# A change to a kernel

A Trainium2 kernel in raw Bass. Each change is traced through the code before it is run; then its result is given, and at the end why.

## The inputs

From the reference program:

~~~python
D_MODEL = 1024
BATCH = 1
SEQ = 256
DEPTH = 2
N_MIXERS = 2
N_HEADS = 16
HEAD_DIM = D_MODEL // N_HEADS
BLOCK_Q = 128
POOL_WINDOWS = (2, 4, 8, 16)
N_POOL_GROUPS = len(POOL_WINDOWS)
POOL_GROUP = D_MODEL // N_POOL_GROUPS
D_FF = 2816
PLE_DIM = 256
EPS = 1e-6
N_MIXERS_2 = 3
HEAD_DIM_2 = 64
N_HEADS_2 = D_MODEL // HEAD_DIM_2
D_FF_2 = 4 * D_MODEL
ROPE_THETA = 10000.0
NORM_EPS = 1e-6
NEG_INF = -1e30
NSA_KV_GROUPS = 4
NSA_CMP_LEN = 32
NSA_CMP_STRIDE = 16
NSA_CMP_HIDDEN = 4 * HEAD_DIM_2
NSA_SEL_LEN = 64
NSA_TOP_N = 16
NSA_WINDOW = 512
NSA_SEL_QBLOCK = 32
NSA_FORCE_BONUS = 1000.0
FOX_QBLOCK = 128
SWA_KV_HEADS = 2
SWA_WINDOW = 128
BAND_QBLOCK = 128
N_LAYERS_A = len(range(0, DEPTH, N_MIXERS_2))
N_LAYERS_B = len(range(1, DEPTH, N_MIXERS_2))
N_LAYERS_C = len(range(2, DEPTH, N_MIXERS_2))
_drawn_inputs = setup_inputs
def setup_inputs(seed=0):
    out = dict(first_inputs(seed))
    for name, value in second_inputs(seed + 1).items():
        if name != "x":
            out[name + "_2"] = value
    return out
def setup_inputs(seed=0):
    import zlib
    import numpy as np
    out = dict(_drawn_inputs(seed))
    spreads = {}
    factors = {'q_norm': 4.208, 'k_norm': 4.619, 'norm_ple': 5.321}
    for name, (base, spread) in spreads.items():
        noise = np.random.default_rng([zlib.crc32(name.encode()), seed]).standard_normal(out[name].shape)
        drawn = base * np.exp(spread * noise) if base else spread * noise
        out[name] = jnp.asarray(drawn.astype(out[name].dtype))
    for name, factor in factors.items():
        out[name] = (out[name] * factor).astype(out[name].dtype)
    return out
~~~

## The kernel

This version passes the check below. Parts that the changes do not touch are left out, as marked.

~~~python
from contextlib import ExitStack
import numpy as np
import concourse.bass as bass
from concourse import mybir
P = 128
TOKENS, DM = 256, 1024
TT = TOKENS // P
KC = DM // P
HEADS, DH = 16, 64
PAIRS = HEADS // 2
SLOT_HEAD = (0, 2, 1, 3)
GROUPS = 4
HG = HEADS // GROUPS
PLE = 256
D_FF, D_MLP = 2816, 4096
FFN_BLOCKS = D_FF // 256
MLP_BLOCKS = D_MLP // 256
HID = 4 * 256 + 8
HC = 2
WINDOWS = (2, 4, 8, 16)
CMP_LEN, CMP_STRIDE = 32, 16
NCMP = (TOKENS - CMP_LEN) // CMP_STRIDE + 1
NWIN = GROUPS * NCMP
CPAD = 32
CMP_HID = 256
EPS = 1e-6
QSCALE = DH ** -0.5
# ... lines 28 to 33 stand in the diff
    ("ffn", FFN_U), ("stick", 16), ("ffn", FFN_U), ("ple", 5),
    ("ffn", FFN_U), ("pool", 6), ("ffn", FFN_U), ("ple", 5),
    ("nsa", 19), ("mlp", MLP_U), ("fox", 17), ("mlp", MLP_U),
]
# ... lines 38 to 55 left out
ACT_AT = 10240
# ... lines 57 to 70 left out
    def __init__(self, nc, ctx, name, free=0):
        self.sem = ctx.enter_context(nc.semaphore(name))
        self.free = free
        self.seen = {}
    def due(self, who, step=1, turn=None):
        v = self.seen.get(who, 0 if who == "pe" else self.free) + step
        self.seen[who] = v
        if turn is not None:
            v = v + turn.i * turn.each[self]
        return self.sem, v
class Turn:
    def __init__(self, i, each, units):
        self.i, self.each, self.units = i, each, units
def network_kernel(nc, stream, x_in, consts_in, cols_in, p_in, count_in, table_in, out):
# ... lines 85 to 89 left out
    for kind, n in stages:
# ... lines 91 to 95 left out
    with ctx:
# ... lines 97 to 101 left out
        hT_hi, hT_lo = sb("hT_hi", KC * TOKENS, f32r), sb("hT_lo", KC * TOKENS, f32r)
        hid_hi, hid_lo = sb("hid_hi", HID, f32r), sb("hid_lo", HID, f32r)
        arena = sb("arena", NARENA)
        sil = sb("sil", TT * 512)
# ... lines 106 to 109 left out
        R = spare[:, 0:TOKENS]
        ps = ctx.enter_context(nc.psum_tensor("ps", [P, 8 * 512], f32))
        def bank(b, a=0, n=512):
            return ps[:, b * 512 + a:b * 512 + a + n]
        def at(off, n):
            return arena[:, off:off + n]
        def f(ap):
            return ap.bitcast(f32)
# ... lines 118 to 126 left out
        HIDK, HIDV = at(NSA_WIN + 1024, 256), at(ACT_AT, 1024)
# ... lines 128 to 140 left out
        def chunk(t, c, n=1):
            return t[:, c * TOKENS:(c + n) * TOKENS]
# ... lines 143 to 158 left out
        def S(name, free=0):
# ... lines 160 to 163 left out
        hi_done, lo_done, unit_used = S("hi_done"), S("lo_done"), S("unit_used")
# ... lines 165 to 167 left out
        hT_full, hT_hi_done, hT_ready = S("hT_full"), S("hT_hi_done"), S("hT_ready")
        gu_full, scaled, silu_done, second_scaled = S("gu_full"), S("scaled"), S("silu_done"), S("second_scaled")
        hid_ready, hid_hi_done, hid_split = S("hid_ready"), S("hid_hi_done"), S("hid_split")
        acc_full = S("acc_full")
        proj_full, proj_free = S("proj_full"), [S("proj_free0", 3), S("proj_free1", 3)]
# ... lines 173 to 190 left out
        split = {"act": 0, "dve": 0}
        blocks_done = {"pe": 0, "act": 0, "dve": 0}
# ... lines 193 to 217 left out
        def _(pe):
            me = "pe"
            def unit_ready(u, t=None):
                pe.wait_ge(lo_done.sem, u + 1 + (t.i * t.units if t else 0))
# ... lines 222 to 225 left out
            def columns(us, fresh=False, mid={}, own=None):
                per = KC // len(us)
                b0 = 2 * (blocks_done[me] % 3) if own is None else own
                blocks_done[me] += 1
                for tok in range(TT):
                    free = proj_free[tok].due(me)
# ... lines 232 to 249 left out
            def tile3(dst, u, a, b_hi, b_lo, start, stop):
                return three(dst, unit_cols(w_hi, u, a, P), unit_cols(w_lo, u, a, P), b_hi, b_lo, start, stop)
            def half(b0, m):
                return bank(b0 + m // 2, (m % 2) * TOKENS, TOKENS)
            def up(us, b0, tiles, full, fresh, t=None, mid={}):
                per = KC // len(us)
                for k in range(KC):
                    if k in mid:
                        mid[k]()
                    u = us[k // per]
                    if k % per == 0:
                        unit_ready(u, t)
                    if fresh:
                        pe.wait_ge(*hT_ready.due(me))
                    for m in range(tiles):
                        mm = tile3(half(b0, m), u, ((k % per) * tiles + m) * P, chunk(hT_hi, k), chunk(hT_lo, k),
                                   k == 0 and m % 2 == 0, k == KC - 1)
                        if full and (k, m) == (KC - 1, 1):
# ... lines 268 to 277 stand in the diff
                        mm = tile3(half(4, m), v, ((k % 4) * 4 + m % 4) * P, chunk(hT_hi, k), chunk(hT_lo, k),
                                   k == 0 and m % 2 == 0, k == KC - 1)
                        if (k, m) in ((4, 0), (KC - 1, 4), (KC - 1, 6), (KC - 1, 7)):
                            mm.then_inc(unit_used.sem, 1)
                        elif k == KC - 1 and m % 2 == 1:
                            mm.then_inc(acc_full.sem, 1)
            def sum_squares(pairs, b):
                for p in pairs:
                    pe.wait_ge(*squares_ready.due(me))
                    for c in (2 * p, 2 * p + 1):
                        for tok in range(TT):
                            mm = nc.tensor.matmul(bank(b, tok * P, P), at(SQUARES + c * TOKENS + tok * P, P), K("ones"),
                                                  start=c + tok == 0, stop=c == KC - 1, skip_group_check=True)
                if pairs[-1] == 3:
                    mm.then_inc(sums_full.sem, 1)
            def spread(b):
                pe.wait_ge(*rstd_ready.due(me))
                for tok in range(TT):
                    mm = nc.tensor.matmul(bank(b, TOKENS + tok * P, P), rstd[:, tok:tok + 1].broadcast_to((P, P)), ident, start=True, stop=True, skip_group_check=True)
                mm.then_inc(rstd_full.sem, 1)
            def sums(s):
                if s:
                    pe.wait_ge(x_ready.sem, 4 * s)
                else:
                    pe.wait_ge(const_in.sem, 16)
                squares_ready.due(me, 4)
                pe.wait_ge(*squares_added.due(me))
                for tok in range(TT):
                    mm = nc.tensor.matmul(bank(7, tok * P, P), at(SQUARES + tok * P, P), K("ones"), start=tok == 0, stop=True, skip_group_check=True)
                mm.then_inc(sums_full.sem, 1)
# ... lines 308 to 350 stand in the diff
                for tok in range(TT):
                    pe.wait_ge(*proj_free[tok].due(me))
                up(us, b0, 4, proj_full, fresh, None, mid)
            def head(off, h, a=0, n=TOKENS):
# ... lines 355 to 358 left out
            def stick(s, u0):
# ... lines 360 to 430 left out
            def softmax_attention(jobs, q_of, k_of, v_of, prologue, v_ready=None):
                heads_before = hT_ready.seen[me]
                def scores(n):
# ... lines 434 to 445 left out
                    one = br != "fox"
# ... lines 447 to 476 left out
                def weighted(n):
                    g, br = jobs[n]
                    first = n == 0 or jobs[n - 1][0] != g
                    last = n == len(jobs) - 1 or jobs[n + 1][0] != g
# ... lines 481 to 497 left out
                    if last:
                        mm.then_inc(hT_full.sem, 1)
                prologue(scores)
                for n in range(len(jobs)):
                    transposed(n)
                    if n + 2 < len(jobs):
# ... lines 504 to 513 stand in the diff
                    mm = nc.tensor.transpose(bank(6, tok * HEADS, HEADS), MINUS_C[0:HEADS, tok * P:(tok + 1) * P], ident[0:HEADS, 0:HEADS])
                mm.then_inc(c_full.sem, 1)
                pe.wait_ge(*slot_split.due(me))
                for tok in range(TT):
                    pe.wait_ge(*proj_free[tok].due("pe_all", 12))
                pe.wait_ge(*c_taken.due(me))
                def v_ready():
                    for tok in range(TT):
                        pe.wait_ge(*proj_free[tok].due("pe_all"))
                def prologue(scores):
                    scores(0)
                    columns([u0 + 11, u0 + 12], mid={2: lambda: scores(1)}, own=6)
# ... lines 526 to 532 stand in the diff
            def cmp_keys(g):
                return arena[rows_of(g * HG), CMP_K:CMP_K + P]
            def nsa(s, u0):
                def rot(banks):
                    for b in range(TT):
                        pe.wait_ge(*proj_free[b].due("pe_rot"))
# ... lines 539 to 603 left out
                    scores(1)
                    compress()
                softmax_attention(
                    NSA_JOBS, lambda h, a, n: arena[rows_of(h), QT + (h // (2 * HG) * HG + h % HG) * TOKENS + a:][:, 0:n],
# ... lines 608 to 614 stand in the diff
                rstd_ready.due(me)
                columns([u0 + 2, u0 + 3])
                ub = u0 + 4
                unit_ready(ub)
                for tok in range(TT):
                    proj_free[tok].due("pe_u", 6)
                for c in range(KC):
                    if c % 4 == 0:
                        for tok in range(TT):
                            pe.wait_ge(*proj_free[tok].due("pe_u"))
# ... lines 625 to 635 left out
                for g in range(4):
# ... lines 637 to 641 left out
                    mm.then_inc((acc_full if g < 3 else unit_used).sem, 1)
            def ple(s, u0):
# ... lines 644 to 647 left out
                pe.wait_ge(rstd_read.sem, norm_of[s] + 1 - sum(kind in ("stick", "pool") for kind, _ in stages[:s]))
                for m in range(KC):
                    for c in range(2):
                        mm = tile3(half(4, m), u0 + 4, c * DM + m * P, chunk(hid_hi, c), chunk(hid_lo, c),
                                   c == 0 and m % 2 == 0, c == 1)
# ... lines 653 to 666 stand in the diff
            def split_to(n, t=None):
                n = min(n, units_total)
                while split[me] < n:
                    u = split[me]
                    split[me] += 1
                    more = t.i * t.units if t else 0
                    act.wait_ge(raw_in[u % RAW].sem, 16 * (u // RAW + 1) + (t.i * (16 * t.units // RAW) if t else 0))
                    if u >= RING:
                        act.wait_ge(unit_used.sem, u - RING + 1 + more)
                    r = u % RAW
                    nc.scalar.activation(unit_cols(w_hi, u, 0, UNIT), raw[:, r * UNIT:(r + 1) * UNIT], ACT.Copy).then_inc(hi_done.sem, 1)
            def step(ins):
                ins.then_inc(act_step.sem, 1)
                act.wait_ge(*act_step.due(me))
            def prepare(s):
                if s and stages[s - 1][0] == "ple":
                    act.wait_ge(unit_used.sem, starts[s] - 1)
                for b in range(4):
# ... lines 685 to 689 left out
                    for c in (2 * b, 2 * b + 1):
                        nc.scalar.activation(chunk(hT_hi, c), xs(c), ACT.Copy, scale=C("gains", s * KC + c, 1)).then_inc(hT_hi_done.sem, 1)
                    nc.scalar.activation(at(SQUARES + b * 512, 512), xs(2 * b, 2), ACT.Square).then_inc(squares_ready.sem, 1)
            def square_acc(end):
                for b in range(4):
                    if b < 3:
                        act.wait_ge(*acc_full.due(me))
                    else:
# ... lines 698 to 739 stand in the diff
                blocks_done[me] += 1
                nc.scalar.activation(dst, src if parts == 1 else src.rearrange("p (s d) -> p s d", s=parts), ACT.Copy, scale=rstd[:, 0:1]).then_inc(proj_free[0].sem, 1)
            def transposed_high(n):
                act.wait_ge(*hT_full.due(me))
                nc.scalar.activation(chunk(hT_hi, 2 * n, 2), bank(6 + n % 2), ACT.Copy).then_inc(hT_hi_done.sem, 1)
            def stick(s, u0):
# ... lines 746 to 843 left out
            def nsa(s, u0):
# ... lines 845 to 869 left out
                for fc in range(2):
                    ins = nc.scalar.activation(HIDK[:, fc * P:(fc + 1) * P].rearrange("p (g c) -> p g c", g=GROUPS)[:, :, 0:NCMP],
# ... lines 872 to 875 left out
            def pool(s, u0):
                act.wait_ge(rstd_ready.sem, norm_of[s] + 1)
                for b in range(2):
                    b0 = 2 * (blocks_done[me] % 3)
# ... lines 880 to 891 left out
            def ple(s, u0):
# ... lines 893 to 900 left out
            nc.scalar.activation(q_gain8, C("q_gain"), ACT.Copy, scale=QSCALE).then_inc(proj_free[0].sem, 3)
            for s, ((kind, n), u0) in enumerate(zip(stages, starts)):
                if kind == "ple":
                    act.wait_ge(*row_in.due(me, 16))
                    act.wait_ge(unit_used.sem, u0 - 1)
                    nc.scalar.activation(chunk(hid_hi, 0, 2), at(9216, 512), ACT.Copy).then_inc(p_hi_done.sem, 1)
                prepare(s)
                if s == 0:
                    act.wait_ge(const_in.sem, 16)
                    nc.scalar.activation(hid_hi[:, HID - 8:HID], ident[:, 0:8], ACT.Copy)
# ... lines 911 to 922 stand in the diff
                    acc_full.due(me, 3)
                if kind == "pool":
                    row_in.due(me, 16)
        @block.vector
        def _(dve):
            me = "dve"
            def split_to(n, t=None):
                n = min(n, units_total)
                while split[me] < n:
                    u = split[me]
                    split[me] += 1
                    dve.wait_ge(hi_done.sem, u + 1 + (t.i * t.units if t else 0))
                    r = u % RAW
                    nc.vector.tensor_tensor(unit_cols(w_lo, u, 0, UNIT), raw[:, r * UNIT:(r + 1) * UNIT], f(unit_cols(w_hi, u, 0, UNIT)),
                                            ALU.subtract).then_inc(lo_done.sem, 1)
            def step(ins):
                ins.then_inc(dve_step.sem, 1)
                dve.wait_ge(*dve_step.due(me))
            def low(s, pair):
                for c in (2 * pair, 2 * pair + 1):
                    dve.wait_ge(*hT_hi_done.due(me))
                    nc.vector.scalar_tensor_tensor(chunk(hT_lo, c), xs(c), C("gains", s * KC + c, 1), f(chunk(hT_hi, c)), ALU.mult, ALU.subtract).then_inc(hT_ready.sem, 1)
            def mean_square(b):
                dve.wait_ge(*sums_full.due(me))
                nc.vector.tensor_scalar(var, ps[:, b * 512:b * 512 + TT * P:P], 1.0 / DM, EPS, ALU.mult, ALU.add).then_inc(var_ready.sem, 1)
            def take_rstd(b):
                dve.wait_ge(*rstd_full.due(me))
                nc.vector.tensor_copy(R, bank(b, TOKENS, TOKENS)).then_inc(rstd_read.sem, 1)
                dve.wait_ge(*rstd_read.due(me))
            def by_token(n):
                return R.unsqueeze(1).broadcast_to((P, n, TOKENS))
            def chunked(ap):
                return ap.rearrange("p (c t) -> p c t", t=TOKENS)
            def times_rstd(dst, src, scale=None):
# ... lines 957 to 985 stand in the diff
                    h = HC if last else 0
# ... lines 987 to 1011 stand in the diff
                if kind in POST:
                    mean_square(3)
                    acc_full.due(me, 3)
                    take_rstd(3)
                    def normed_pair(b):
                        for c in (2 * b, 2 * b + 1):
                            ins = nc.vector.scalar_tensor_tensor(at(c * TOKENS, TOKENS), bank(4 + b, (c % 2) * TOKENS, TOKENS), C("post_gains", post * KC + c, 1), R,
                                                                 ALU.mult, ALU.mult)
                        ins.then_inc(normed.sem, 1)
# ... lines 1021 to 1039 left out
                for b in range(4):
# ... lines 1041 to 1045 left out
                    if kind == "ple":
                        dve.wait_ge(*sg_ready.due(me))
                        step(nc.vector.tensor_tensor(at(b * 512, 512), at(b * 512, 512), acc, ALU.mult))
                        ins = nc.vector.tensor_tensor(xb, xb, at(b * 512, 512), ALU.add)
                    elif kind == "ffn":
                        ins = nc.vector.scalar_tensor_tensor(xb, acc, 0.5, xb, ALU.mult, ALU.add)
                    elif kind == "stick":
                        ins = nc.vector.tensor_tensor(xb, acc, xb, ALU.add)
                    else:
                        for c in (2 * b, 2 * b + 1):
                            ins = nc.vector.scalar_tensor_tensor(xs(c), bank(4 + b, (c % 2) * TOKENS, TOKENS), C("pool_scale", c, 1), xs(c), ALU.mult, ALU.add)
# ... lines 1057 to 1068 left out
            def evacuate_t(dsts, done, scale=None):
                b0 = 2 * (blocks_done[me] % 3)
# ... lines 1071 to 1135 left out
            def softmax_attention(jobs, gates=None, early=(), spare={}):
# ... lines 1137 to 1139 left out
                def masked_scores(n):
# ... lines 1141 to 1144 left out
                    if br == "cmp":
                        S = at(s0, 256)
# ... lines 1147 to 1149 left out
                        for t in range(TT):
                            ins = nc.vector.tensor_tensor(s4[:, t], c4[:, t], m3[:, t].unsqueeze(1).broadcast_to((P, HG, CPAD)), ALU.add)
# ... lines 1152 to 1158 left out
                    if br != "fox":
                        nc.vector.tensor_tensor(sA, ps[:, b0 * 512:(b0 + 2) * 512].rearrange("p (h k) -> p h k", h=HG),
                                                K("mask").unsqueeze(1).broadcast_to((P, HG, 2 * P)), ALU.add)
                        ins = nc.vector.tensor_tensor(sB, bank(b0 + 2).rearrange("p (h k) -> p h k", h=HG),
                                                      K("mask", P, P).unsqueeze(1).broadcast_to((P, HG, P)), ALU.add)
                    else:
                        for s in range(HG):
                            h = HG * g + SLOT_HEAD[s]
                            nc.vector.scalar_tensor_tensor(sA[:, s], ps[:, b0 * 512 + s * 256:b0 * 512 + (s + 1) * 256], cq[:, HEADS + h:HEADS + h + 1], K("mask"), ALU.add, ALU.add)
                            ins = nc.vector.scalar_tensor_tensor(sB[:, s], bank(b0 + 2, s * P, P), cq[:, h:h + 1], K("mask", P, P), ALU.add, ALU.add)
# ... lines 1169 to 1172 left out
                def weights(n):
# ... lines 1174 to 1180 left out
                    ins = nc.vector.reciprocal(coef, total)
                    if br != "fox":
                        step(ins)
                        ins = nc.vector.tensor_tensor(c3, c3, gates[:, :, HG * g:HG * (g + 1), ("cmp", "slc", "win").index(br)], ALU.mult)
# ... lines 1185 to 1200 left out
                for n in range(len(jobs) + 1):
                    if n < len(jobs):
                        dve.wait_ge(*t_full.due(me))
                        if jobs[n][1] != "cmp":
                            nc.vector.tensor_copy(at(ACT_AT, 512), bank(5)).then_inc(tB_done.sem, 1)
                    if n + 1 < len(jobs):
                        weights(n + 1)
                    if n == len(jobs) or n and jobs[n][0] != jobs[n - 1][0]:
                        transposed_low(jobs[n - 1][0])
                    if n + 2 < len(jobs):
                        masked_scores(n + 2)
                    if n in spare:
                        split_to(spare[n])
            def fox(s, u0):
# ... lines 1215 to 1221 stand in the diff
                step(nc.vector.scalar_tensor_tensor(LOGF, LOGF, 0.0, LOG1P, ALU.min, ALU.subtract))
                nc.vector.tensor_tensor_scan(MINUS_C, K("ones")[:, 0:1].broadcast_to((P, TOKENS)), LOGF, 0.0, ALU.mult, ALU.subtract).then_inc(c_ready.sem, 1)
                dve.wait_ge(*c_ready.due(me))
                nc.vector.tensor_tensor(SLOT_C.rearrange("p (s t) -> p s t", s=HG), MINUS_C.unsqueeze(1).broadcast_to((P, HG, TOKENS)),
                                        K("in_slot").unsqueeze(2).broadcast_to((P, HG, TOKENS)), ALU.mult).then_inc(slot_c.sem, 1)
                dve.wait_ge(*slot_hi.due(me))
                nc.vector.tensor_tensor(SLOT_LO, SLOT_C, f(SLOT_HI), ALU.subtract).then_inc(slot_split.sem, 1)
# ... lines 1229 to 1235 left out
                nc.vector.tensor_scalar(cq, bank(6, 0, 2 * HEADS), -1.0, None, ALU.mult).then_inc(c_taken.sem, 1)
# ... lines 1237 to 1240 left out
            def nsa(s, u0):
# ... lines 1242 to 1286 left out
                def hidden_values():
# ... lines 1288 to 1290 left out
                    for fc in range(2):
                        dst = HIDV[:, fc * 512:(fc + 1) * 512].rearrange("p (g r c) -> p g r c", g=GROUPS, r=HG)
                        for g in range(GROUPS):
                            ins = nc.vector.tensor_copy(dst[:, g, :, 0:NCMP], bank(7, fc * 64 + g * NCMP, NCMP).unsqueeze(1).broadcast_to((P, HG, NCMP)))
# ... lines 1295 to 1306 left out
            def pool(s, u0):
# ... lines 1308 to 1310 left out
                for b in range(2):
                    b0 = 2 * (blocks_done[me] % 3)
# ... lines 1313 to 1332 left out
            def ple(s, u0):
# ... lines 1334 to 1336 left out
                for q in range(4):
                    if q % 2 == 0:
                        dve.wait_ge(*gu_full.due(me))
                    else:
                        dve.wait_ge(unit_used.sem, u0 + 1 + q)
                    times_rstd(at(q * 512, 512), bank(q)).then_inc(scaled.sem, 1)
                    if q == 1:
                        split_to(u0 + 7)
            nc.vector.memset(nhalf, -0.5).then_inc(proj_free[1].sem, 3)
# ... lines 1346 to 1349 left out
                dve.wait_ge(x_in_done[i].sem, 16)
                low(0, 2 * i)
                low(0, 2 * i + 1)
            dve.wait_ge(const_in.sem, 16)
# ... lines 1354 to 1365 stand in the diff
                    nc.vector.tensor_tensor(chunk(hid_lo, 0, 2), at(9216, 512), f(chunk(hid_hi, 0, 2)), ALU.subtract).then_inc(p_ready.sem, 1)
                add_to_x(s, kind, u0 + n, posts)
                posts += kind in POST
        @block.gpsimd
        def _(pool):
            me = "pool"
            def step(ins):
                ins.then_inc(pool_step.sem, 1)
# ... lines 1374 to 1393 left out
            def nsa():
# ... lines 1395 to 1405 left out
                def windows(kv, sig):
                    pool.wait_ge(*sig.due(me, 2))
                    half = CMP_LEN // 2
                    pos = C("cmp_pos", kv * half, half).unsqueeze(2).broadcast_to((P, half, NCMP))
                    for g in range(GROUPS):
# ... lines 1411 to 1414 left out
                        ins = nc.gpsimd.tensor_tensor(dst[:, q:half], src[:, 0:CMP_STRIDE:2, 1:NCMP + 1], pos[:, q:half], ALU.add)
# ... lines 1416 to 1466 left out
                        second_tile_weights(NSA_JOBS if kind == "nsa" else FOX_JOBS)
# ... lines 1468 to 1476 left out
def chunks(w):
    k, n = w.shape[0] // P, w.shape[1]
    return w.reshape(k, P, n).transpose(1, 0, 2).reshape(P, k * n)
def as_units(a):
    n = -(-a.shape[1] // UNIT)
    if a.shape[1] != n * UNIT:
        a = np.concatenate([a, np.zeros((P, n * UNIT - a.shape[1]), a.dtype)], axis=1)
    return [a[:, i * UNIT:(i + 1) * UNIT] for i in range(n)]
def interleave(up, down):
    out = list(up[0])
    for j in range(1, len(up)):
        out += up[j] + down[j - 1]
    return out + down[-1]
def ffn_units(gu, down):
    up = [as_units(chunks(np.concatenate([gu[:, 256 * j:256 * (j + 1)], gu[:, D_FF + 256 * j:D_FF + 256 * (j + 1)]], axis=1)))
# ... lines 1492 to 1499 stand in the diff
def band():
    out = np.zeros((TT, P, len(WINDOWS), TOKENS), np.float32)
    t = np.arange(TOKENS)
    for i, w in enumerate(WINDOWS):
        full = ((t[:, None] <= t[None, :]) & (t[:, None] > t[None, :] - w)).astype(np.float32)
# ... lines 1505 to 1527 left out
def nsa_tables():
# ... lines 1529 to 1532 left out
    first = (i % DH < 32)[:, None]
# ... lines 1534 to 1555 left out
def kernel(**inputs):
# ... lines 1557 to 1559 left out
    units = []
# ... lines 1561 to 1570 left out
    q, kc, vc, ks, vs, kw, vw = np.split(w[:, :2560], [1024 + 256 * i for i in range(6)], axis=1)
    q = q.reshape(DM, 2, 2, HG, DH).transpose(0, 1, 3, 2, 4).reshape(DM, DM)
    units += block_units(np.concatenate([kc, ks, kw, vc, q, vs, vw], axis=1), range(5))
    units += as_units(chunks(np.concatenate([w[:, 2560:], np.zeros((DM, P - 3 * HEADS), np.float32)], axis=1)))
    for kv in range(2):
# ... lines 1576 to 1582 stand in the diff
    arrays = {
        "weights": np.stack(units),
        "x": np.ascontiguousarray(v["x"][0].T.reshape(KC, P, TOKENS).transpose(1, 0, 2).reshape(P, KC * TOKENS)),
        "constants": constants(),
# ... lines 1587 to 1597 left out
~~~

## The check

Each version is built for the chip and then run in the instruction-level simulator with its race detector on. The run must end, and the outputs must be finite and agree with the reference within bounds. A version can fail by a data race, a semaphore race, a deadlock, NaN or inf, wrong values, a read of memory that it has not written, or a refusal by the build. The simulator fills memory that was never written with NaN and refuses most reads of bytes that still belong to an earlier tile.

## Change 1, to the kernel above

~~~diff
--- before.py
+++ after.py
@@ -28,6 +28,7 @@
 NEG = -1e30
 UNIT = 2048
 RAW, RING = 3, 6
+MLP_TURN, MLP_TURNS = 6, 2
 FFN_U = 3 * FFN_BLOCKS
 MLP_U = 2 * MLP_BLOCKS
 STAGES = [
@@ -268,10 +269,12 @@
                             mm.then_inc(full.sem, 1)
                     if k % per == per - 1:
                         mm.then_inc(unit_used.sem, 1)
-            def project(u):
+            def project(u, squares=False):
                 pe.wait_ge(*hT_ready.due(me, GROUPS))
                 for k in range(KC):
                     for m in range(KC):
+                        if squares and k == KC - 1 and m in (4, 6):
+                            sum_squares([m // 2 - 2], 3)
                         v = u + 2 * (m // 4) + k // 4
                         if m % 4 == 0 and k % 4 == 0:
                             unit_ready(v)
@@ -308,43 +311,63 @@
             def post_norm(first):
                 sum_squares(range(first, 4), 3)
                 spread(3)
-            def mlp(s, u0, blocks, ups, banks, turns, per_turn):
-                step = ups + 1
-                def down(u, first, last, t=None):
-                    h = HC if last else 0
-                    unit_ready(u, t)
-                    pe.wait_ge(*hid_split.due(me, turn=t))
-                    for b in range(4):
-                        if last and b == 3 and ups == 1:
-                            sum_squares([0], 3)
-                        for c in range(HC):
-                            for m in (2 * b, 2 * b + 1):
-                                mm = tile3(half(4, m), u, c * DM + m * P, chunk(hid_hi, h + c), chunk(hid_lo, h + c),
-                                           first and c == 0 and m % 2 == 0, last and c == HC - 1)
-                        if b == 3:
+            def down(u, h, first, last, t=None, squares=False):
+                unit_ready(u, t)
+                pe.wait_ge(*hid_split.due(me, turn=t))
+                for b in range(4):
+                    if squares and b == 3:
+                        sum_squares([0], 3)
+                    for c in range(HC):
+                        for m in (2 * b, 2 * b + 1):
+                            if squares and b == 3 and c == 1:
+                                sum_squares([m - 5], 3)
+                            mm = tile3(half(4, m), u, c * DM + m * P, chunk(hid_hi, h + c), chunk(hid_lo, h + c),
+                                       first and c == 0 and m % 2 == 0, last and c == HC - 1)
+                    if b == 3:
+                        mm.then_inc(unit_used.sem, 1)
+                    elif last:
+                        mm.then_inc(acc_full.sem, 1)
+            def ffn(s, u0):
+                def one(j, u, t=None, mid={}):
+                    up([u, u + 1], 2 * (j % 2), 4, gu_full, j == 0, t, mid)
+                    if j:
+                        down(u + 2, 0, j == 1, False, t)
+                one(0, u0, mid={6: lambda: sums(s)})
+                one(1, u0 + 2, mid={2: lambda: spread(7)})
+                u = u0 + 5
+                with pe.Fori(0, 4) as i:
+                    t = Turn(i, {hid_split: 2}, 6)
+                    for b in range(2):
+                        one(2 + b, u + 3 * b, t)
+                hid_split.due(me, 2 * 3)
+                u += 24
+                one(FFN_BLOCKS - 1, u)
+                down(u + 3, HC, False, True)
+            def mlp(s, u0):
+                for k in range(KC):
+                    if k == 0:
+                        unit_ready(u0 + 1)
+                    pe.wait_ge(*hT_ready.due(me))
+                    for j in range(2):
+                        for m in range(2):
+                            mm = tile3(half(j, m), u0 + j, (2 * k + m) * P, chunk(hT_hi, k), chunk(hT_lo, k), k == 0 and m == 0, k == KC - 1)
+                        if k == KC - 1:
                             mm.then_inc(unit_used.sem, 1)
-                        elif last:
-                            mm.then_inc(acc_full.sem, 1)
-                def one(j, u, t=None, mid={}):
-                    up(list(range(u, u + ups)), ups * (j % banks), 2 * ups, gu_full if ups == 2 else None, j == 0, t, mid)
-                    if j:
-                        down(u + ups, j == 1, False, t)
-                norm = {6: lambda: sums(s)}, {2: lambda: spread(7)}
-                if ups == 1:
-                    norm = {}, {1: lambda: sums(s), 4: lambda: spread(7)}
-                one(0, u0, mid=norm[0])
-                one(1, u0 + ups, mid=norm[1])
-                u = u0 + ups + step
-                with pe.Fori(0, turns) as i:
-                    t = Turn(i, {hid_split: per_turn}, per_turn * step)
-                    for b in range(per_turn):
-                        one(2 + b, u + b * step, t)
-                hid_split.due(me, per_turn * (turns - 1))
-                u += turns * per_turn * step
-                for j in range(2 + turns * per_turn, blocks):
-                    one(j, u)
-                    u += step
-                down(u, False, True)
+                sums(s)
+                up([u0 + 2], 2, 2, None, False, mid={5: lambda: spread(7)})
+                down(u0 + 3, 0, True, False)
+                u = u0 + 4
+                with pe.Fori(0, MLP_TURNS) as i:
+                    t = Turn(i, {hid_split: MLP_TURN}, 2 * MLP_TURN)
+                    for b in range(MLP_TURN):
+                        up([u + 2 * b], b % 3, 2, None, False, t)
+                        down(u + 2 * b + 1, (b + 1) % 2 * HC, False, False, t)
+                hid_split.due(me, MLP_TURN * (MLP_TURNS - 1))
+                u += 2 * MLP_TURN * MLP_TURNS
+                up([u], 0, 2, None, False)
+                down(u + 1, HC, False, False)
+                down(u + 2, 0, False, False)
+                down(u + 3, HC, False, True, squares=True)
             def columns_t(us, fresh=False, mid={}):
                 b0 = 2 * (blocks_done[me] % 3)
                 blocks_done[me] += 1
@@ -504,10 +527,27 @@
                         scores(n + 2)
                     weighted(n)
                 s_used.due(me)
+            def logits_and_columns(u0):
+                blocks_done[me] += 1
+                for tok in range(TT):
+                    pe.wait_ge(*proj_free[tok].due(me))
+                for k in range(KC):
+                    if k % 4 == 0:
+                        unit_ready(u0 + (1 if k == 0 else 2))
+                    pe.wait_ge(*hT_ready.due(me))
+                    mm = tile3(half(6, 0), u0 + 1, k * P, chunk(hT_hi, k), chunk(hT_lo, k), k == 0, k == KC - 1)
+                    if k == KC - 1:
+                        mm.then_inc(unit_used.sem, 1)
+                    for m in range(4):
+                        mm = tile3(half(0, m), u0 + 2 * (k // 4), ((k % 4) * 4 + m) * P, chunk(hT_hi, k), chunk(hT_lo, k), k == 0 and m % 2 == 0, k == KC - 1)
+                        if (k, m) == (KC - 1, 1):
+                            mm.then_inc(proj_full.sem, 1)
+                    if k % 4 == 3:
+                        mm.then_inc(unit_used.sem, 1)
             def fox(s, u0):
-                up([u0], 6, 1, None, True)
-                for b in range(4):
-                    columns_t([u0 + 1 + 2 * b, u0 + 2 + 2 * b], mid={} if b else {3: lambda: sums(s), 6: lambda: spread(7)})
+                logits_and_columns(u0)
+                for b in range(1, 4):
+                    columns_t([u0 + 1 + 2 * b, u0 + 2 + 2 * b], mid={1: lambda: sums(s), 5: lambda: spread(7)} if b == 1 else {})
                 columns([u0 + 9, u0 + 10])
                 pe.wait_ge(*c_ready.due(me))
                 for tok in range(TT):
@@ -526,7 +566,7 @@
                 softmax_attention(
                     FOX_JOBS, lambda h, a, n: head(QT, h, a, n), lambda br, h, a, n: head(KT, h, a, n),
                     lambda br, h, tok: at(QKV + 4096 + tok * DM + h * DH, DH), prologue, v_ready)
-                project(u0 + 13)
+                project(u0 + 13, squares=True)
             def rows_of(h):
                 r = DH * (h // HG % 2)
                 return slice(r, r + DH)
@@ -608,7 +648,7 @@
                     lambda br, h, a, n: arena[rows_of(h), KT + (0 if br == "slc" else 512) + h // (2 * HG) * TOKENS + a:][:, 0:n],
                     lambda br, h, tok: at(NSA_KV + (0 if br == "slc" else 512) + tok * 256 + h // HG * DH, DH),
                     prologue)
-                project(u0 + 15)
+                project(u0 + 15, squares=True)
             def pool(s, u0):
                 columns([u0, u0 + 1], fresh=True)
                 sums(s)
@@ -653,14 +693,9 @@
                     if m % 2 == 1:
                         mm.then_inc((acc_full if m < KC - 1 else unit_used).sem, 1)
             for s, ((kind, _), u0) in enumerate(zip(stages, starts)):
-                if kind == "ffn":
-                    mlp(s, u0, FFN_BLOCKS, 2, 2, 4, 2)
-                elif kind == "mlp":
-                    mlp(s, u0, MLP_BLOCKS, 1, 3, 4, 3)
-                else:
-                    {"stick": stick, "ple": ple, "pool": pool, "nsa": nsa, "fox": fox}[kind](s, u0)
+                {"ffn": ffn, "mlp": mlp, "stick": stick, "ple": ple, "pool": pool, "nsa": nsa, "fox": fox}[kind](s, u0)
                 if kind in POST:
-                    post_norm(1 if kind == "mlp" else 0)
+                    post_norm(3 if kind == "mlp" else 2)
         @block.scalar
         def _(act):
             me = "act"
@@ -698,42 +733,55 @@
                         act.wait_ge(unit_used.sem, end)
                     nc.scalar.activation(at(SQUARES + b * 512, 512), bank(4 + b), ACT.Square).then_inc(squares_ready.sem, 1)
                 split_to(end + 5)
-            def mlp(s, u0, blocks, ups, banks, turns, per_turn):
-                step_u = ups + 1
+            def ffn(s, u0):
                 def one(j, u, t=None):
                     more = t.i * t.units if t else 0
-                    if ups == 2:
-                        act.wait_ge(*scaled.due(me, turn=t))
-                        ins = nc.scalar.activation(sil[:, 0:512], sil[:, 0:512], ACT.Silu)
-                    else:
-                        act.wait_ge(unit_used.sem, u + 1 + more)
-                        ins = nc.scalar.activation(sil[:, 0:512], bank(j % banks), ACT.Relu)
-                    ins.then_inc(silu_done.sem, 1)
-                    last = j == blocks - 1
-                    ahead = u + ups + RING
+                    act.wait_ge(*scaled.due(me, turn=t))
+                    nc.scalar.activation(sil[:, 0:512], sil[:, 0:512], ACT.Silu).then_inc(silu_done.sem, 1)
+                    last = j == FFN_BLOCKS - 1
+                    ahead = u + 2 + RING
                     if not last and j:
                         split_to(ahead - 1, t)
                     act.wait_ge(*hid_ready.due(me, turn=t))
                     if j and not last:
-                        act.wait_ge(unit_used.sem, u + step_u + more)
+                        act.wait_ge(unit_used.sem, u + 3 + more)
                     nc.scalar.activation(chunk(hid_hi, HC if last else 0, HC), at(ACT_AT, 512), ACT.Copy).then_inc(hid_hi_done.sem, 1)
                     split_to(ahead - 1 if last else ahead, t)
                 one(0, u0)
-                one(1, u0 + ups)
-                u = u0 + ups + step_u
-                each = {scaled: per_turn, hid_ready: per_turn}
-                with act.Fori(0, turns) as i:
-                    t = Turn(i, each, per_turn * step_u)
-                    for b in range(per_turn):
-                        one(2 + b, u + b * step_u, t)
-                if ups == 2:
-                    scaled.due(me, per_turn * (turns - 1))
-                hid_ready.due(me, per_turn * (turns - 1))
-                split[me] += (turns - 1) * per_turn * step_u
-                u += turns * per_turn * step_u
-                for j in range(2 + turns * per_turn, blocks):
-                    one(j, u)
-                    u += step_u
+                one(1, u0 + 2)
+                u = u0 + 5
+                with act.Fori(0, 4) as i:
+                    t = Turn(i, {scaled: 2, hid_ready: 2}, 6)
+                    for b in range(2):
+                        one(2 + b, u + 3 * b, t)
+                scaled.due(me, 2 * 3)
+                hid_ready.due(me, 2 * 3)
+                split[me] += 3 * 6
+                u += 24
+                one(FFN_BLOCKS - 1, u)
+            def mlp(s, u0):
+                def one(j, used, ahead, t=None, free=None):
+                    more = t.i * t.units if t else 0
+                    act.wait_ge(unit_used.sem, used + more)
+                    nc.scalar.activation(sil[:, 0:512], bank(j % 3), ACT.Relu).then_inc(silu_done.sem, 1)
+                    split_to(ahead - 1, t)
+                    act.wait_ge(*hid_ready.due(me, turn=t))
+                    if free is not None:
+                        act.wait_ge(unit_used.sem, free + more)
+                    nc.scalar.activation(chunk(hid_hi, j % 2 * HC, HC), at(ACT_AT, 512), ACT.Copy).then_inc(hid_hi_done.sem, 1)
+                    split_to(ahead, t)
+                one(0, u0 + 1, u0 + 6)
+                one(1, u0 + 2, u0 + 7)
+                one(2, u0 + 3, u0 + 8, free=u0 + 4)
+                u = u0 + 4
+                with act.Fori(0, MLP_TURNS) as i:
+                    t = Turn(i, {hid_ready: MLP_TURN}, 2 * MLP_TURN)
+                    for b in range(MLP_TURN):
+                        one(3 + b, u + 2 * b + 1, u + 2 * b + 6, t, u + 2 * b + 2)
+                hid_ready.due(me, MLP_TURN * (MLP_TURNS - 1))
+                split[me] += 2 * MLP_TURN * (MLP_TURNS - 1)
+                u += 2 * MLP_TURN * MLP_TURNS
+                one(MLP_BLOCKS - 1, u + 1, u + 6, free=u + 2)
             def evacuate(dst, parts=1, own=None):
                 act.wait_ge(*proj_full.due(me))
                 src = bank(2 * (blocks_done[me] % 3) if own is None else own)
@@ -911,12 +959,7 @@
                 elif kind == "ffn":
                     nc.scalar.preload_act_table(ACT.Silu)
                 split_to(u0 + {"mlp": 6, "ffn": 6}.get(kind, 5))
-                if kind == "ffn":
-                    mlp(s, u0, FFN_BLOCKS, 2, 2, 4, 2)
-                elif kind == "mlp":
-                    mlp(s, u0, MLP_BLOCKS, 1, 3, 4, 3)
-                else:
-                    {"stick": stick, "ple": ple, "pool": pool, "nsa": nsa, "fox": fox}[kind](s, u0)
+                {"ffn": ffn, "mlp": mlp, "stick": stick, "ple": ple, "pool": pool, "nsa": nsa, "fox": fox}[kind](s, u0)
                 if kind in POST:
                     square_acc(u0 + n)
                 else:
@@ -957,29 +1000,21 @@
                 if scale is None:
                     return nc.vector.tensor_tensor(chunked(dst), chunked(src), by_token(2), ALU.mult)
                 return nc.vector.scalar_tensor_tensor(chunked(dst), chunked(src), scale, by_token(2), ALU.mult, ALU.mult)
-            def mlp(s, u0, blocks, ups, banks, turns, per_turn):
-                step_u = ups + 1
+            def ffn(s, u0):
+                second = at(ACT_AT + 512, 512)
                 def one(j, u, t=None):
-                    second = at(ACT_AT + 512, 512)
-                    if ups == 2:
-                        b0 = 2 * (j % banks)
-                        dve.wait_ge(*gu_full.due(me, turn=t))
-                        times_rstd(sil[:, 0:512], bank(b0)).then_inc(scaled.sem, 1)
-                        dve.wait_ge(unit_used.sem, u + 2 + (t.i * t.units if t else 0))
-                        times_rstd(second, bank(b0 + 1)).then_inc(second_scaled.sem, 1)
-                        dve.wait_ge(*silu_done.due(me, turn=t))
-                        dve.wait_ge(*second_scaled.due(me, turn=t))
-                        factors = sil[:, 0:512], second
-                    else:
-                        dve.wait_ge(*silu_done.due(me, turn=t))
-                        times_rstd(second, sil[:, 0:512]).then_inc(second_scaled.sem, 1)
-                        dve.wait_ge(*second_scaled.due(me, turn=t))
-                        factors = second, second
+                    b0 = 2 * (j % 2)
+                    dve.wait_ge(*gu_full.due(me, turn=t))
+                    times_rstd(sil[:, 0:512], bank(b0)).then_inc(scaled.sem, 1)
+                    dve.wait_ge(unit_used.sem, u + 2 + (t.i * t.units if t else 0))
+                    times_rstd(second, bank(b0 + 1)).then_inc(second_scaled.sem, 1)
+                    dve.wait_ge(*silu_done.due(me, turn=t))
+                    dve.wait_ge(*second_scaled.due(me, turn=t))
                     if j:
                         dve.wait_ge(*hid_split.due(me, turn=t))
-                    nc.vector.tensor_tensor(at(ACT_AT, 512), *factors, ALU.mult).then_inc(hid_ready.sem, 1)
-                    last = j == blocks - 1
-                    ahead = u + ups + RING
+                    nc.vector.tensor_tensor(at(ACT_AT, 512), sil[:, 0:512], second, ALU.mult).then_inc(hid_ready.sem, 1)
+                    last = j == FFN_BLOCKS - 1
+                    ahead = u + 2 + RING
                     if not last and j:
                         split_to(ahead - 1, t)
                     dve.wait_ge(*hid_hi_done.due(me, turn=t))
@@ -987,25 +1022,53 @@
                     nc.vector.tensor_tensor(chunk(hid_lo, h, HC), at(ACT_AT, 512), f(chunk(hid_hi, h, HC)), ALU.subtract).then_inc(hid_split.sem, 1)
                     split_to(ahead - 1 if last else ahead, t)
                 mean_square(7)
-                split_to(u0 + (5 if ups == 2 else 4))
+                split_to(u0 + 5)
                 take_rstd(7)
                 one(0, u0)
-                one(1, u0 + ups)
-                u = u0 + ups + step_u
-                each = {silu_done: per_turn, second_scaled: per_turn, hid_hi_done: per_turn, hid_split: per_turn}
-                if ups == 2:
-                    each[gu_full] = per_turn
-                with dve.Fori(0, turns) as i:
-                    t = Turn(i, each, per_turn * step_u)
-                    for b in range(per_turn):
-                        one(2 + b, u + b * step_u, t)
+                one(1, u0 + 2)
+                u = u0 + 5
+                each = {silu_done: 2, second_scaled: 2, hid_hi_done: 2, hid_split: 2, gu_full: 2}
+                with dve.Fori(0, 4) as i:
+                    t = Turn(i, each, 6)
+                    for b in range(2):
+                        one(2 + b, u + 3 * b, t)
                 for sig, n in each.items():
-                    sig.due(me, n * (turns - 1))
-                split[me] += (turns - 1) * per_turn * step_u
-                u += turns * per_turn * step_u
-                for j in range(2 + turns * per_turn, blocks):
-                    one(j, u)
-                    u += step_u
+                    sig.due(me, n * 3)
+                split[me] += 3 * 6
+                u += 24
+                one(FFN_BLOCKS - 1, u)
+                hid_split.due(me)
+            def mlp(s, u0):
+                second = at(ACT_AT + 512, 512)
+                def one(j, ahead, t=None):
+                    dve.wait_ge(*silu_done.due(me, turn=t))
+                    times_rstd(second, sil[:, 0:512]).then_inc(second_scaled.sem, 1)
+                    dve.wait_ge(*second_scaled.due(me, turn=t))
+                    if j:
+                        dve.wait_ge(*hid_split.due(me, turn=t))
+                    nc.vector.tensor_tensor(at(ACT_AT, 512), second, second, ALU.mult).then_inc(hid_ready.sem, 1)
+                    split_to(ahead - 1, t)
+                    dve.wait_ge(*hid_hi_done.due(me, turn=t))
+                    h = j % 2 * HC
+                    nc.vector.tensor_tensor(chunk(hid_lo, h, HC), at(ACT_AT, 512), f(chunk(hid_hi, h, HC)), ALU.subtract).then_inc(hid_split.sem, 1)
+                    split_to(ahead, t)
+                mean_square(7)
+                split_to(u0 + 6)
+                take_rstd(7)
+                one(0, u0 + 6)
+                one(1, u0 + 7)
+                one(2, u0 + 8)
+                u = u0 + 4
+                each = {silu_done: MLP_TURN, second_scaled: MLP_TURN, hid_hi_done: MLP_TURN, hid_split: MLP_TURN}
+                with dve.Fori(0, MLP_TURNS) as i:
+                    t = Turn(i, each, 2 * MLP_TURN)
+                    for b in range(MLP_TURN):
+                        one(3 + b, u + 2 * b + 6, t)
+                for sig, n in each.items():
+                    sig.due(me, n * (MLP_TURNS - 1))
+                split[me] += 2 * MLP_TURN * (MLP_TURNS - 1)
+                u += 2 * MLP_TURN * MLP_TURNS
+                one(MLP_BLOCKS - 1, u + 6)
                 hid_split.due(me)
             def add_to_x(s, kind, end, post):
                 more = s + 1 < len(stages)
@@ -1215,7 +1278,7 @@
                 mean_square(7)
                 split_to(u0 + 6)
                 take_rstd(7)
-                dve.wait_ge(unit_used.sem, u0 + 1)
+                dve.wait_ge(unit_used.sem, u0 + 2)
                 step(nc.vector.tensor_tensor(LOGF, bank(6, 0, TOKENS), R, ALU.mult))
                 nc.vector.tensor_scalar(LOGF, LOGF, C("b_f"), None, ALU.add).then_inc(fl_soft.sem, 1)
                 dve.wait_ge(*l_ready.due(me))
@@ -1354,12 +1417,7 @@
             nc.vector.tensor_copy(hid_lo[:, HID - 8:HID], ident[:, 0:8])
             for s, ((kind, n), u0, nxt) in enumerate(zip(stages, starts, stages[1:] + [("", 0)])):
                 split_to(u0 + (5 if kind in ("stick", "pool") else 3))
-                if kind == "ffn":
-                    mlp(s, u0, FFN_BLOCKS, 2, 2, 4, 2)
-                elif kind == "mlp":
-                    mlp(s, u0, MLP_BLOCKS, 1, 3, 4, 3)
-                else:
-                    {"stick": stick, "ple": ple, "pool": pool, "nsa": nsa, "fox": fox}[kind](s, u0)
+                {"ffn": ffn, "mlp": mlp, "stick": stick, "ple": ple, "pool": pool, "nsa": nsa, "fox": fox}[kind](s, u0)
                 if nxt[0] == "ple":
                     dve.wait_ge(*p_hi_done.due(me))
                     row_in.due(me, 16)
@@ -1492,8 +1550,9 @@
           for j in range(FFN_BLOCKS)]
     return interleave(up, [as_units(chunks(down[256 * j:256 * (j + 1)])) for j in range(FFN_BLOCKS)])
 def mlp_units(w_up, w_down):
-    return interleave([as_units(chunks(w_up[:, 256 * j:256 * (j + 1)])) for j in range(MLP_BLOCKS)],
-                      [as_units(chunks(w_down[256 * j:256 * (j + 1)])) for j in range(MLP_BLOCKS)])
+    up = [as_units(chunks(w_up[:, 256 * j:256 * (j + 1)])) for j in range(MLP_BLOCKS)]
+    down = [as_units(chunks(w_down[256 * j:256 * (j + 1)])) for j in range(MLP_BLOCKS)]
+    return up[0] + interleave(up[1:], down[:-1]) + down[-1]
 def block_units(w, order):
     return [u for b in order for u in as_units(chunks(w[:, 512 * b:512 * (b + 1)]))]
 QKV_ORDER = [0, 2, 1, 3, 4, 5]
@@ -1576,7 +1635,8 @@
         units += as_units(chunks(v["nsa_cmp_w1_2"][0, kv]))
     units += block_units(v["nsa_w_out_2"][0], range(2)) + mlp_units(v["mlp_w_up_2"][0], v["mlp_w_down_2"][0])
     w = v["fox_w_in_2"][0]
-    units += as_units(chunks(np.concatenate([w[:, 3072:], np.zeros((DM, P - HEADS), np.float32)], axis=1))) + block_units(w[:, :3072], QKV_ORDER)
+    logits, qkv = as_units(chunks(np.concatenate([w[:, 3072:], np.zeros((DM, P - HEADS), np.float32)], axis=1))), block_units(w[:, :3072], QKV_ORDER)
+    units += qkv[:1] + logits + qkv[1:]
     units += block_units(v["fox_w_out_2"][0], range(2)) + mlp_units(v["mlp_w_up_2"][1], v["mlp_w_down_2"][1])
     t = np.arange(TOKENS)
     counts = np.stack([np.float32(1) / np.minimum(t + 1, w).astype(np.float32) for w in WINDOWS])
~~~

### Trace

Step 1. Hunks in order.
- `MLP_TURN, MLP_TURNS = 6, 2`: new loop constants.
- `project(u, squares)`: `sum_squares` into bank 3 between the k = 7 tiles.
- PE `down`, `ffn`, `mlp`: mlp runs three ups before the first down. Banks 0 to 2 and 4 to 7, both halves of `hid_hi`/`hid_lo`, `hid_split`, `unit_used`.
- `logits_and_columns`, PE `fox`: logits in bank 6 interleaved with the first block in banks 0 and 1. `sums` and `spread` move to the second block.
- `project(..., squares=True)` for fox and nsa; `post_norm(3 or 2)`.
- ACT and DVE `ffn`/`mlp` split in two, with new `unit_used` thresholds and `split_to` targets.
- DVE fox waits `u0 + 2` instead of `u0 + 1`.
- Host: `mlp_units` and fox unit orders.

Step 2. mlp unit order. Each up and each down is one 2048-column unit. `up[0] + interleave(up[1:], down[:-1]) + down[-1]` gives up0, up1, up2, down0, up3, down1, ..., up15 at +28, down13 at +29, down14 at +30, down15 at +31. PE loop: `up([u + 2 * b])` with u = u0+4 is up(3+b), and `u + 2*b + 1` is down(1+b). Twelve passes end at up14/down12, and the tail takes +28, +29, +30, +31. The order matches, with 32 units.

Step 3. mlp banks and hid halves. up j uses bank j%3; inside the loop b%3 equals (3+b)%3, and six passes keep it on the second trip. up3 overwrites bank 0 after down0, which waited for `hid_split` 1, later than relu 0's read. ACT block 3+b writes half (3+b)%2 after `free` = u+2b+2, the completion of down(1+b), which read half (1+b)%2. Block 15: free = u0+30 is down13's completion, in the same half. DVE's `hid_lo` write waits for `hid_hi_done`, which ACT increments behind that wait. No overwrite remains.

Step 4. mlp counts. PE `hid_split`: 1 + 12 + 3 = 16. ACT `hid_ready`: 3 + 12 + 1. DVE `silu_done`, `second_scaled`, `hid_hi_done`: 16 each; its `hid_split` is 15 waits plus the final `due`. Splits: ACT is at u0+8 before the loop and adds 12 units per trip, so `split[me] += 12` brings u0+32. Twelve is a multiple of RAW 3 and RING 6, so slots repeat. The counts agree.

Step 5. Can mlp stall? Before `sums(s)` PE needs units u0 and u0+1. DVE has `split_to(u0 + 3)` from its stage loop before `mean_square(7)`, so `lo_done` is at least u0+3. `sums` then runs, and DVE's `split_to(u0 + 6)` needs ACT's `split_to(u0 + 6)`, made before mlp. In the loop ACT splits u+2b+4 before `hid_ready`, needing `unit_used` u+2b-1, already met. It flows.

Step 6. `ffn`. Banks 2*(j%2), `down(u + 2, 0, j == 1, ...)`, loop of 4 x 2, tail at u0+29, last down at half HC, remainders 2*3 and split += 18: the old values with ups = 2. Nothing moves.

Step 7. Squares inside `project` and the last `down`. Pair 0 before (k=7, m=4): bank 4 was signalled at (7,1); pair 1 before m=6: bank 5 at (7,3). In `down`, pairs 0, 1, 2 come at b == 3, after `acc_full` for banks 4, 5, 6. `post_norm` takes the rest, and pair 3 raises `sums_full`. The writes go to bank 3 while the open accumulation is in bank 7; the Trainium skill's PSUM page confines a `first_mm` clear to its own bank, so the partial sums survive. Whether ACT reaches `square_acc` before PE needs it depends partly on its omitted fox and nsa lines.

Step 8. Fox unit order and logits. The units are A0, logits, A1, then the rest, and `u0 + 2 * (k // 4)` picks u0 and u0+2. `unit_used` goes u0+1 at k = 3, u0+2 at the last logits tile, u0+3 at the end. DVE's wait for u0+2 therefore covers bank 6. The `hT_ready` waits stay at eight.

Step 9. Bank of the first fox block. PE writes `half(0, m)`, banks 0 and 1, while other blocks and the evacuations use `2 * (blocks_done[me] % 3)`. Is the count a multiple of 3 here? Pool's `due("pe_u", 6)` implies six blocks for stick, and pool has two. nsa's lines are left out. Its weights have five 512-column blocks, which would give 13 and slot 1, banks 2 and 3. `due("pe_all", 12)` fits 13 too if stick ends that count at 6. In that case the evacuation would read finite stale values. The printed lines do not settle it.

Step 10. Can fox reach `sums`? Previously `sums(s)` sat at k = 3 of the first columns block, needing units u0 and u0+1 only. Now it is `{1: lambda: sums(s), 5: ...}` at b == 1, whose units are `[u0 + 3, u0 + 4]`. `columns_t` goes through `up`, which at k = 0 does `unit_ready(u, t)`: `lo_done` >= u0+4. The mid at k = 1 comes after that wait.

Step 11. Who brings `lo_done` to u0+4? Only DVE increments it. Its stage loop gives `split_to(u0 + (5 if kind in ("stick", "pool") else 3))`, so 3 for fox, through unit u0+2. `fox` on DVE then opens with `mean_square(7)`, which waits for `sums_full`. The `split_to(u0 + 6)` stands behind it.

Step 12. Did DVE run ahead earlier? The preceding mlp ends with `split_to(u + 6)`, u = u0m+28, so u0m+34 = end+2, which is fox's u0+2. The stage loop adds one unit, reaching u0+3. `add_to_x` is partly left out and could split more. Its printed lines contain no split, and a target of 3 with further splits after `mean_square` fits a DVE that has not gone ahead.

Step 13. The cycle on the printed lines: PE holds at `unit_ready(u0 + 3)` for `lo_done` u0+4; DVE holds in `mean_square(7)` for `sums_full`; PE's `sums` is behind its own wait. ACT cannot help: its `hi_done` may be ahead, but `lo_done` is DVE's. Queues issue in order, so neither engine passes its wait. This would be fixed, not dependent on schedule.

Step 14. Weighing. The mlp rewrite, the squares and the unit orders hold. The moved `sums` needs one low-part unit that DVE makes only after the result of `sums`: a deadlock at fox, unless an omitted line of `add_to_x` splits ahead. The fixed bank 0 of step 9 is second, giving wrong values. The stall would be met first, so a deadlock is forecast, with real doubt from the omitted lines.

Verdict before the run: it deadlocks (chance of passing: 33 in 100).

### Result

The version deadlocked.

~~~text
DeadlockException: Deadlock detected!
simulate(): machine quiescent with 40 timeline(s) still parked — deadlock:
  core 0 I-10163: parked on SemWait { wait: SyncWait { sync_type: semaphore, id: 190, ant_name: Some("fl_soft"), wait_mode: sem_ge_imm, wait_value: Some(1), wait_reg: None }, receive_overhead_ns: 8 }
  core 0 I-11949: parked on SemWait { wait: SyncWait { sync_type: semaphore, id: 116, ant_name: Some("sums_full"), wait_mode: sem_ge_imm, wait_value: Some(13), wait_reg: None }, receive_overhead_ns: 7 }
[cut]
~~~

## Trying a fix

Steps 10 to 13 found it: `sums_full` at 13 is likely fox's `mean_square(7)`, and `fl_soft` at 1 awaits the DVE line behind it. The message is cut. DVE must split unit `u0 + 3` first. Step 9's fixed bank is mended too, since evacuations follow `blocks_done`.

~~~diff
--- before.py
+++ after.py
@@ -529,4 +529,5 @@
                 s_used.due(me)
             def logits_and_columns(u0):
+                b0 = 2 * (blocks_done[me] % 3)
                 blocks_done[me] += 1
                 for tok in range(TT):
@@ -540,5 +541,5 @@
                         mm.then_inc(unit_used.sem, 1)
                     for m in range(4):
-                        mm = tile3(half(0, m), u0 + 2 * (k // 4), ((k % 4) * 4 + m) * P, chunk(hT_hi, k), chunk(hT_lo, k), k == 0 and m % 2 == 0, k == KC - 1)
+                        mm = tile3(half(b0, m), u0 + 2 * (k // 4), ((k % 4) * 4 + m) * P, chunk(hT_hi, k), chunk(hT_lo, k), k == 0 and m % 2 == 0, k == KC - 1)
                         if (k, m) == (KC - 1, 1):
                             mm.then_inc(proj_full.sem, 1)
@@ -1417,5 +1418,5 @@
             nc.vector.tensor_copy(hid_lo[:, HID - 8:HID], ident[:, 0:8])
             for s, ((kind, n), u0, nxt) in enumerate(zip(stages, starts, stages[1:] + [("", 0)])):
-                split_to(u0 + (5 if kind in ("stick", "pool") else 3))
+                split_to(u0 + (5 if kind in ("stick", "pool", "fox") else 3))
                 {"ffn": ffn, "mlp": mlp, "stick": stick, "ple": ple, "pool": pool, "nsa": nsa, "fox": fox}[kind](s, u0)
                 if nxt[0] == "ple":
~~~

`lo_done` reaches u0+5 before `mean_square(7)`, enough for both units of the second block. ACT splits to u0+5 in `square_acc`, needing `unit_used` u0-1, which the finished mlp has passed. The bank now follows the evacuation's rotation whatever the count is. The risks are bank reuse behind left-out lines of `add_to_x`, thresholds in fox's left-out lines, and a fault in the final mlp; the same code ran before fox, so a pass is likelier. Chance of passing: 80 in 100.

The patched version passed the check.

The run confirms that fox and the last mlp end with values within bounds; it was not on a chip. The patch cures the stall. The two changes ran together, so the `b0` change, whose need rests on left-out block counts, is unproven alone. DVE gives up starting `mean_square(7)` before units u0+3 and u0+4 are split. "DVE must split unit `u0 + 3` first" holds only with PE's order kept: `sums(s)` could stand before block 1's `columns_t`.

## Why change 1 failed

The deciding rule comes from the code: each queue meets its waits in order, and two waits need each other. The old kernel put `sums` at k = 3 of unit u0+1 and `spread` at k = 6 of u0+2, both covered by DVE's split to u0+3. A chip would hang too, since the Trainium skill's page on debugging hangs names unsatisfiable semaphore waits as a cause.

The trace in hindsight. Steps 10 to 13 decide it, and they hold: u0+4 needed, u0+3 supplied.

Step 7 is false in "the open accumulation is in bank 7" for pair 0 in `project`: before (k=7, m=4), `half(4, m)` leaves banks 6 and 7 both open. Its conclusion holds, as the squares go to bank 3.

The result settles step 12's doubt: the left-out lines of `add_to_x` did not bring the low parts far enough.

Step 9 rested on left-out nsa lines. Its 6 + 2 + 5 = 13 gives slot 1, so the fixed bank 0 was likely a second fault, whose evacuation was not run because the stall came first. The patched version takes `b0` from `blocks_done[me] % 3` and does not have it.

To carry over. When a reduction that another engine waits for is moved to a later weight block, compare the highest unit the producer must await before it with the units that the consumer has split before its own wait. An interleaved copy of a block helper must also write the banks that the block's evacuation reads: the rotating ones here, or fixed ones that both sides name, as `own=6` does.
